# A change to a kernel

A Trainium2 kernel in raw Bass. Each change is traced through the code before it is run; then its result is given, and at the end why.

## The inputs

From the reference program:

~~~python
D_MODEL = 2048
BATCH = 1
SEQ = 512
DEPTH = 2
DEC_BATCH = 8
DEC_SEQ = 1
PAST_LEN = 512
PAGE_SIZE = 128
N_META = 16
NORM_EPS = 1e-6
POOL_WIDTH = D_MODEL // 2
POOL_WINDOWS = (2, 4, 8, 16)
POOL_GROUP = POOL_WIDTH // len(POOL_WINDOWS)
POOL_CTX = max(POOL_WINDOWS) - 1
ATTN_WIDTH = D_MODEL // 2
DA_HEADS = 8
DA_VDIM = ATTN_WIDTH // DA_HEADS
DA_QKDIM = DA_VDIM // 2
DA_SCALE = DA_QKDIM ** -0.5
ROT_DIM = DA_QKDIM // 4
ROPE_THETA = 500000.0
LAMBDA_INIT = 0.8 - 0.6 * math.exp(-0.3 * 0)
Q_BLOCK = 128
EVEN_SPLITS = [POOL_WIDTH, 2 * POOL_WIDTH, 2 * POOL_WIDTH + ATTN_WIDTH,
               2 * POOL_WIDTH + 2 * ATTN_WIDTH, 2 * POOL_WIDTH + 3 * ATTN_WIDTH]
EVEN_IN = 2 * POOL_WIDTH + 4 * ATTN_WIDTH
GLA_HEADS = 4
GLA_KW = D_MODEL // 2
GLA_VW = D_MODEL
GLA_KDIM = GLA_KW // GLA_HEADS
GLA_VDIM = GLA_VW // GLA_HEADS
GLA_RANK = 16
GLA_TAU = 16.0
GLA_CHUNK = 64
ODD_SPLITS = [GLA_KW, 2 * GLA_KW, 2 * GLA_KW + GLA_VW, 2 * GLA_KW + 2 * GLA_VW]
~~~

The reference program's inputs, by name, type and shape:

~~~text
x_prompt: float32 [1, 512, 2048]
x_sample: float32 [8, 1, 2048]
cache_k: float32 [40, 128, 8, 128]
cache_v: float32 [40, 128, 8, 128]
state_pool: float32 [8, 15, 1024]
state_gla: float32 [8, 4, 256, 512]
page_table: int32 [8, 4]
meta_tokens: float32 [16, 2048]
pre_norm_0: float32 [2048]
post_norm_0: float32 [2048]
w_in_0: float32 [2048, 6144]
pool_w_0: float32 [4, 256, 256]
pool_scale_0: float32 [1024]
lambda_q1_0: float32 [64]
lambda_k1_0: float32 [64]
lambda_q2_0: float32 [64]
lambda_k2_0: float32 [64]
subln_0: float32 [128]
w_out_0: float32 [2048, 2048]
pre_norm_1: float32 [2048]
post_norm_1: float32 [2048]
w_in_1: float32 [2048, 6160]
gla_wa2_1: float32 [16, 1024]
gla_ba_1: float32 [1024]
gla_norm_1: float32 [512]
w_out_1: float32 [2048, 2048]
~~~

## The kernel

This version passes the check below. Parts that the changes do not touch are left out, as marked.

~~~python
from contextlib import ExitStack
import numpy as np
import concourse.bass as bass
from concourse import mybir
F32 = mybir.dt.float32
F32R = mybir.dt.float32r
I32 = mybir.dt.int32
ALU = mybir.AluOpType
ACT = mybir.ActivationFunctionType
AX = mybir.AxisListType
P = 128
D = 2048
KT = D // P
HC = KT // 2
META, SEQ, NB = 16, 512, 8
TP = META + SEQ
T = TP + NB
TH = T // 2
TT = 4
TAIL = TP - TT * P
TB = T - TT * P
EPS = 1e-6
NH, PAIRS = 8, 4
PAGE, NPG = 128, 4
SCALE = 64 ** -0.5
LAM_INIT = 0.2
CTX = 15
GH, GK, GV, RANK, TAU = 4, 256, 512, 16, 16.0
SUB = 32
PRE0, POST0, PRE1, POST1, PSC, BA, GN, SUBG, SUBG8 = 0, 16, 32, 48, 64, 72, 80, 84, 85
C_U, C_PG, C_Q, C_K, C_V, C_AG = (1024 * i for i in range(6))
G_Q, G_K, G_V, G_G, G_LR = 0, 1024, 2048, 4096, 6144
KOFF = [0, 32, 96, 192]
# ... lines 34 to 40 stand in the diff
        for phase, names, times in phases:
            self.start[phase], self.names[phase] = start, list(names)
            start += len(names) * times
    def at(self, phase, name, i=0):
        names = self.names[phase]
        return self.sem, (i * len(names) + (self.start[phase] + names.index(name) + 1)) * self.by
    def before(self, phase, name, i=0):
# ... lines 48 to 54 left out
PAIR_PLAN = {
    2: "RQ0A RQ1A", 4: "RK0A RK1A", 5: "KT0A KT1A", 6: "RQ0B RQ1B",
    8: "RK0B RK1B S0A", 9: "KT0B KT1B S1A PT0A", 10: "VT0A VT1A S2A PT1A O0A", 11: "PT2A O1A S3A",
    12: "O2A S4A", 13: "PT3A PT4A", 14: "O3A O4A VT0B VT1B", 15: "SS0A SS1A",
    16: "S0B SG ST", 17: "PT0B S1B", 18: "PT1B O0B S2B", 19: "SD PT2B O1B S3B V0",
# ... lines 60 to 81 stand in the diff
N_OUT0 = len(PAIR_TILES) * PAIRS
N_LR = N_OUT0 + KT
N_HEAD = N_LR + 1
N_OUT1 = N_HEAD + len(HEAD_TILES) * GH
X_SPLIT = {"in0": 0, "out0": KT, "in1": 2 * KT, "out1": 3 * KT}
X_ORDER = {"in0": list(range(KT)), "out0": [0, 1, 2, 3, 4, 5, 8, 9, 10, 11, 12, 13, 6, 14, 15, 7],
           "in1": list(range(KT)), "out1": list(range(KT))}
def constants():
# ... lines 90 to 118 left out
    fold = (np.arange(P)[:, None] % 32 == np.arange(NB)[None, :]).astype(float)
    lower = np.concatenate([lower, fold], 1)
    return [np.ascontiguousarray(a, dtype=np.float32) for a in (both, first, lower)]
def build(nc, A, O, n_both, n_first, n_second):
    y_prompt, y_sample, k_prompt, v_prompt, pool_prompt, gla_prompt, k_sample, v_sample, pool_sample, gla_sample = O
    ctx = ExitStack()
    with ctx:
        def sb(name, shape, dt=F32, where=ctx):
            return where.enter_context(nc.sbuf_tensor(name, shape, dt))
        def sem(name):
            return ctx.enter_context(nc.semaphore(name))
# ... lines 130 to 140 left out
        cols = sb("cols", [P, 96])
# ... lines 142 to 144 left out
        stat = sb("stat", [P, 32])
        ident, ones = both[:, 0:P], both[:, P:2 * P]
# ... lines 147 to 150 left out
        score = ctx.enter_context(nc.psum_tensor("score", [P, 1024], F32))
# ... lines 152 to 173 left out
        s_fd, s_fa = sem("s_fd"), sem("s_fa")
        s_store = sem("s_store")
        full = Signal(s_full, [("pair", PAIR_JOBS, PAIRS), ("head", HEAD_JOBS, GH)])
        free_d = Signal(s_fd, [("credit", "ab", 1), ("pair", BY_DVE["pair"], PAIRS), ("head", BY_DVE["head"], GH)])
        free_a = Signal(s_fa, [("credit", "ab", 1), ("pair", BY_ACT["pair"], PAIRS), ("head", BY_ACT["head"], GH)])
# ... lines 179 to 184 left out
        def bank_of(phase, job):
            return scratch[JOBS[phase].index(job) % 2]
# ... lines 187 to 196 left out
            def link(self, ins):
                self.mark(ins)
                self.eng.wait_ge(self.sem, self.value())
# ... lines 200 to 211 left out
        ro_ready = sig("ro_ready", ("pair", ["A", "B", "s"], PAIRS), ("head", ["o"], GH))
# ... lines 213 to 227 left out
        chunks = [str(c) for c in range(5)]
# ... lines 229 to 231 left out
        ed_exp = sig("ed_exp", ("head", chunks[1:], GH))
        ed_ready = sig("ed_ready", ("head", chunks[1:], GH))
        s_c0, s_wa2, s_cols = sem("s_c0"), sem("s_wa2"), sem("s_cols")
        s_maskr = sem("s_maskr")
        s_vs, s_vb = sem("s_vs"), [sem("s_vb0"), sem("s_vb1")]
# ... lines 237 to 243 stand in the diff
        xin = [sb(f"xin{i}", [P, D], where=stage) for i in range(5)]
        rows = sb("rows", [85, P], where=stage)
        stage.close()
        stage = ExitStack()
# ... lines 248 to 287 left out
        sb1 = lambda name, shape, dt=F32: sb(name, shape, dt, stage)
# ... lines 289 to 294 left out
        fold = lower[:, P:P + NB]
        qd = sb1("qd", [P, 2, 32 * NB])
        srow = tef[:, 0:GV]
        lrT = sb1("lrT", [RANK, T])
        wa2 = sb1("wa2", [RANK, GK])
        gq = sb1("gq", [P, 2, T])
        gk = sb1("gk", [P, 2, T])
        gb = sb1("gb", [P, 2, T])
        gv = sb1("gv", [P, TT + 1, GV])
        eq = sb1("eq", [P, 2, P])
        ek = sb1("ek", [P, 2, KLEN])
        ed = sb1("ed", [P, 2, P])
        el = sb1("el", [P, 2, P])
        kd = sb1("kd", [P, GK])
# ... lines 309 to 314 stand in the diff
        eg = sb1("eg", [P, 2, NB])
        sst = [sb1(f"sst{i}", [P, 2, GV]) for i in range(2)]
        vb = [sb1(f"vb{i}", [P, GV]) for i in range(2)]
        stage.close()
        w_in0, w_out0, w_in1, w_out1 = A["w_in_0"], A["w_out_0"], A["w_in_1"], A["w_out_1"]
        eps, one = stat[:, 0:1], stat[:, 1:2]
        score2 = score[:].rearrange("p (b n) -> p b n", b=2)
# ... lines 322 to 324 left out
        def wchunk(w, col, kc, width=P):
            return w[kc * HC * P:(kc + 1) * HC * P, bass.ds(col, width)].rearrange("(k p) n -> p k n", p=P)
# ... lines 327 to 329 left out
        def head_col(i, s):
            kind, j = HEAD_TILES[i][0], int(HEAD_TILES[i][1])
# ... lines 332 to 342 left out
        def _(sp):
            def load(n, kc, w, col, width=P):
                src = wchunk(w, col, kc, width)
                sp.wait_ge(s_lo, 2 * n + kc + 1)
                sp.dma_start(wraw[:, kc, :, 0:width], src).then_inc(s_raw[kc], 16)
# ... lines 348 to 368 left out
            def pair(g, skip=0):
# ... lines 370 to 379 left out
                for c in range(skip, 24):
# ... lines 381 to 406 left out
                    if c == 14:
                        src = sn_dram[bass.ds(g, 1)].rearrange("o b (c e) -> (o b c) e", e=1)
                        sp.wait_ge(s_sns, g * 16 + 16)
                        sp.dma_start(small2[0:4 * NB, 40:41], src).then_inc(s_sn, 16)
# ... lines 411 to 451 left out
        def _(pool):
            def lo(c, slot, width=P):
                kc = slot % 2
# ... lines 455 to 457 left out
            def accumulate(r, j, k):
# ... lines 459 to 461 left out
                else:
                    pool.wait_ge(s_acc, (r - 1) * KT + k)
                    pool.tensor_tensor(acc[:], acc[:], sq_of[j], ALU.add).then_inc(s_acc, 1)
# ... lines 465 to 472 left out
            def out_proj(r, n0, i, par, last=False, narrow=False):
                n, slot = n0 + 2 * i + par, (2 * (n0 + par) + 2) % 4
                if not last:
                    for kc in range(2):
                        lo(2 * n + 2 + kc, slot + kc, RANK if narrow else P)
                if not (last or narrow):
                    accumulate(r, par, 2 * i + par)
            for par in range(2):
                out_proj(1, N_OUT0, 0, par)
            with pool.Fori(1, KT // 2 - 1) as i:
                for par in range(2):
                    out_proj(1, N_OUT0, i, par)
            out_proj(1, N_OUT0, KT // 2 - 1, 0)
            out_proj(1, N_OUT0, KT // 2 - 1, 1, narrow=True)
            for kc in range(2):
                lo(2 * N_HEAD + kc, (2 * N_HEAD + kc) % 4)
# ... lines 489 to 500 stand in the diff
                for par in range(2):
                    out_proj(3, N_OUT1, i, par)
            out_proj(3, N_OUT1, KT // 2 - 1, 0)
            out_proj(3, N_OUT1, KT // 2 - 1, 1, last=True)
        @block.scalar
        def _(act):
            chain = Chain(s_a, act)
            def split(n, kc, par, width=P):
                act.wait_ge(s_raw[kc], n * 16 + 16)
                act.wait_ge(s_tile, n + 1)
                act.activation(whi[:, 2 * par + kc, :, 0:width], wraw[:, kc, :, 0:width], ACT.Copy).then_inc(s_hi, 1)
            def square(r, j, k, src, ready=None):
                if not (isinstance(k, int) and r == 1 and k < 2):
                    act.wait_ge(s_acc, (r - 1) * KT + k - 1)
                act.activation(sq_of[j] if src.shape[1] == T else (tz, te)[j][:], src, ACT.Square).then_inc(s_sq, 1)
            def finish_rms(r):
                act.wait_ge(s_ss, r + 1)
                chain.link(act.activation(rstd[:], score2[:, :, 0:TH], ACT.Ln, scale=1.0 / D, bias=eps))
                act.activation(rstd[:], rstd[:], ACT.Exp, scale=-0.5).then_inc(s_rstd, 1)
# ... lines 520 to 526 left out
            act.sem_inc(s_fa, 2)
            for s_credit in (s_kout, s_qk, s_snr, *s_vout, s_uout, exp_done.sem, *s_sout, s_gout):
                act.sem_inc(s_credit, 1)
            squares = [x[:].rearrange("p k t -> p (k t)")[:, a:a + D] for x, a in ((xhi, 0), (xhi, D), (xhi, 2 * D), (xhi, 3 * D), (xlo, 0))]
            for i in range(1, 20, 2):
                tt, kq = TILE_ORDER[i // 4], i % 4
                w = P if tt < TT else TB
                if kq == 1:
                    act.wait_ge(s_xin[tt], 32 if tt in (0, 4) else 16)
                    act.activation(squares[tt][0:w], xin[tt][0:w, :], ACT.Square, accum_out=stat[0:w, 2 + tt:3 + tt]).then_inc(s_tok, 1)
# ... lines 537 to 545 left out
            for k in range(KT):
                act.activation(xhi[:, k, :], mix[:, k, :], ACT.Copy, scale=cols[:, PRE0 + k:PRE0 + k + 1]).then_inc(s_xhi, 1)
                if k == 2:
                    split(0, 1, 0)
                if k == 5:
                    act.wait_ge(s_tok, 5)
                    chain.link(act.activation(stat[:, 2:7], stat[:, 2:7], ACT.Ln, scale=1.0 / D, bias=eps))
                    act.activation(stat[:, 8:13], stat[:, 2:7], ACT.Exp, scale=-0.5).then_inc(s_tok, 1)
            act.wait_ge(s_lam, 1)
            act.activation(lam[:, 6:8], lam[:, 4:6], ACT.Exp).then_inc(s_lam, 1)
            def sigmoid(phase, name, n, i):
# ... lines 557 to 559 left out
                act.activation(te[:], te[:], ACT.Exp, scale=-1.0).then_inc(sigmoid_ready.sem, 1)
            def x_hi(stage, a, b):
                for i in range(a, b):
                    k = X_ORDER[stage][i]
                    if i == 0:
                        act.wait_ge(s_tile, (N_OUT0 if stage == "out0" else N_OUT1) + 2)
                        act.wait_ge(*(free_d.at("pair", "PO11", PAIRS - 2) if stage == "out0" else (s_head, GH - 1)))
                    if stage == "out0" and k == 6:
                        act.wait_ge(*free_d.at("pair", "PO01", PAIRS - 1))
                    if stage == "out0" and k == 7:
                        act.wait_ge(*free_d.at("pair", "PO11", PAIRS - 1))
# ... lines 571 to 574 left out
                    act.activation(xhi[:, k, :], mix[:, k, :], ACT.Copy).then_inc(s_xhi, 1)
            def pair(g, last=False):
                n0 = 12 * g
                def k_rows(hb):
                    h, x = 2 * g + hb, "AB"[hb]
                    act.wait_ge(*full.at("pair", "KT0" + x, g))
                    act.wait_ge(s_kout, 32 * g + (16 * hb + 1))
                    act.copy(ktok[:], bank_of("pair", "KT0" + x)[:].rearrange("p (t e) -> p t e", t=TT)).then_inc(s_fa, 1)
                    act.wait_ge(*full.at("pair", "KT1" + x, g))
                    act.wait_ge(s_qk, 96 * g + (48 * hb + 1))
                    act.wait_ge(s_snr, g + 1)
                    act.copy(qk_tok[0:TB, :, hb, :], bank_of("pair", "KT1" + x)[0:TB, 0:2 * P].rearrange("p (a e) -> p a e", a=2)).then_inc(s_fa, 1)
                    act.wait_ge(*free_a.at("pair", "KT1" + x, g))
# ... lines 588 to 591 left out
                def v_rows(hb):
                    h, x = 2 * g + hb, "AB"[hb]
                    act.wait_ge(s_vout[hb], 48 * g + 1)
                    act.wait_ge(*full.at("pair", "VT0" + x, g))
                    act.copy(vtok[hb][:, 0:TT, :], bank_of("pair", "VT0" + x)[:].rearrange("p (t e) -> p t e", t=TT)).then_inc(s_fa, 1)
                    act.wait_ge(*full.at("pair", "VT1" + x, g))
                    act.copy(vtok[hb][0:TB, TT, :], bank_of("pair", "VT1" + x)[0:TB, 0:P]).then_inc(s_fa, 1)
                    act.wait_ge(*free_a.at("pair", "VT1" + x, g))
# ... lines 600 to 602 left out
                def exps(t, hb):
                    act.wait_ge(*max_ready.at("pair", f"{t}{'AB'[hb]}", g))
                    if t < TT:
                        n = (t + 1) * P
                        for m in range(2):
                            last = act.activation(prob[:, m, 0:n], score2[:, m, 0:n], ACT.Exp, bias=small[:, 2 + m:3 + m],
                                                  scale=SCALE, accum_out=small[:, 4 + m:5 + m])
                    else:
                        last = act.activation(probw[0:2 * TAIL, 0:TP], score[0:2 * TAIL, 0:TP], ACT.Exp,
                                              bias=small[0:2 * TAIL, 2:3], scale=SCALE, accum_out=small[0:2 * TAIL, 4:5])
# ... lines 613 to 616 left out
                def o_rstd(hb):
                    x, half = "AB"[hb], TP // 2
                    for a in range(2):
                        act.wait_ge(*full.at("pair", f"SS{a}{x}", g))
                        act.activation(pd[:, a * half:(a + 1) * half], bank_of("pair", f"SS{a}{x}")[:, 0:half], ACT.Ln,
                                       scale=1.0 / P, bias=eps).then_inc(s_fa, 1)
                    act.wait_ge(*free_a.at("pair", f"SS1{x}", g))
                    act.activation(pd[:, 0:TP], pd[:, 0:TP], ACT.Exp, scale=-0.5).then_inc(ro_ready.sem, 1)
                for s in range(24):
# ... lines 626 to 642 left out
                    if s == 17:
                        act.wait_ge(*max_ready.at("pair", "s", g))
                        act.activation(sprob[:], sprob[:], ACT.Exp, bias=small2[0:32, 34:35], scale=SCALE, accum_out=small2[0:32, 35:36])
                        act.activation(small2[0:32, 36:37], small2[0:32, 40:41], ACT.Exp, bias=small2[0:32, 34:35], scale=SCALE).then_inc(exp_done.sem, 1)
                    if s == 21:
                        act.wait_ge(*full.at("pair", "UT", g))
                        act.wait_ge(s_uout, 32 * g + 1)
                        act.copy(utok[0:TB, :], bank_of("pair", "UT")[0:TB, 0:256]).then_inc(s_fa, 1)
                        act.wait_ge(*free_a.at("pair", "UT", g))
# ... lines 652 to 656 left out
                    if s == 23:
                        if last:
                            x_hi("out0", 0, 2)
                        act.wait_ge(*free_d.at("pair", "W", g))
                        act.activation(small2[:, 0:16], small[:, 32:48], ACT.Square).then_inc(osq_ready.sem, 1)
                        for a in range(2):
                            act.wait_ge(*full.at("pair", f"SS{a}B", g))
                            act.activation(pd[:, a * TP // 2:(a + 1) * TP // 2], bank_of("pair", f"SS{a}B")[:, 0:TP // 2], ACT.Ln,
                                           scale=1.0 / P, bias=eps).then_inc(s_fa, 1)
                        act.wait_ge(*full.at("pair", "SN", g))
                        act.activation(small2[:, 16:32], bank_of("pair", "SN")[:, 0:16], ACT.Ln, scale=1.0 / P, bias=eps).then_inc(s_fa, 1)
                        act.wait_ge(*free_a.at("pair", "SN", g))
                        act.activation(pd[:, 0:TP], pd[:, 0:TP], ACT.Exp, scale=-0.5).then_inc(ro_ready.sem, 1)
                        act.activation(small2[:, 16:32], small2[:, 16:32], ACT.Exp, scale=-0.5).then_inc(ro_ready.sem, 1)
# ... lines 671 to 703 left out
            for k in range(KT):
                act.wait_ge(s_hn, k + 1)
                act.dma_start(h_dram[1, k], mix[:, k, :]).then_inc(s_hst, 16)
                act.activation(xhi[:, k, :], mix[:, k, :], ACT.Copy, scale=cols[:, PRE1 + k:PRE1 + k + 1]).then_inc(s_xhi, 1)
# ... lines 708 to 711 left out
            def head(s, last_head=False):
                n0 = N_HEAD + 12 * s
                def decay_logs(j):
# ... lines 715 to 719 left out
                    act.activation(tef, tef, ACT.Ln, bias=one).then_inc(s_ga, 1)
                def decays(c):
                    c0, w = c * P, P if c < TT else TAIL
                    act.wait_ge(*dq_ready.at("head", str(c), s))
                    act.activation(eq[:, :, 0:w], eq[:, :, 0:w], ACT.Exp, scale=1.0 / TAU)
                    for j in range(2):
                        for i in range(4 if c < TT else 1):
                            m, ref = (SUB * (i + 1), 4 * c + i) if c < TT else (TAIL, 16)
                            act.activation(ek[:, j, KOFF[i]:KOFF[i] + m], gb[:, j, c0:c0 + m], ACT.Exp,
                                           scale=-1.0 / TAU, bias=refs[:, j, ref:ref + 1])
                        last = act.activation(el[:, j, 0:w], gb[:, j, c0:c0 + w], ACT.Exp, scale=-1.0 / TAU, bias=lastr[:, j, c:c + 1])
                    last.then_inc(dec_ready.sem, 1)
                def decay_start(c):
# ... lines 733 to 741 stand in the diff
                    act.wait_ge(*full.at("head", f"VT1{j}", s))
                    act.copy(gv[0:TB, TT, j * P:(j + 1) * P], bank_of("head", f"VT1{j}")[0:TB, 0:P]).then_inc(s_fa, 1)
                def fetch_s(b):
                    i = b % 2
                    act.wait_ge(s_so, 8 * s + b - 1) if b >= 2 else None
                    act.wait_ge(s_sout[i], 64 * s + (16 * (b // 2) + 1))
                    act.dma_start(sst[i][:], A["state_gla"][b, bass.ds(s, 1)].rearrange("o (j p) v -> p (o j) v", p=P)).then_inc(s_st[i], 16)
                    act.dma_start(vb[i][:], vs_dram[bass.ds(s, 1), b, :].to_broadcast([P, GV])).then_inc(s_vb[i], 16)
                def decay_s(b):
                    i = b % 2
                    act.wait_ge(s_st[i], 64 * s + 16 * (b // 2 + 1))
                    for j in range(2):
                        last = act.activation(sst[i][:, j, :], sst[i][:, j, :], ACT.Copy, scale=eg[:, j, b:b + 1])
# ... lines 755 to 759 left out
                for c in range(24):
# ... lines 761 to 764 left out
                    if c == 4:
                        act.wait_ge(s_refs, s + 1)
                        act.activation(elast[:], lastr[:], ACT.Exp)
                        act.activation(eg[:], gb[:, :, TP:T], ACT.Exp, scale=1.0 / TAU).then_inc(s_last, 1)
                    if c in (2, 4, 6, 8): v_rows((c - 2) // 2)
                    if c == 9:
                        act.wait_ge(*free_a.at("head", "VT13", s))
                        act.dma_start(vs_dram[bass.ds(s, 1)].rearrange("o b v -> (o b) v"), gv[TAIL:TB, TT, :]).then_inc(s_vs, 16)
# ... lines 773 to 784 left out
                    if c in (17, 19, 21, 23):
                        for b in (c - 17, c - 16):
                            store_s(b)
                        for b in (c - 15, c - 14) if c < 23 else ():
# ... lines 789 to 827 stand in the diff
                chain.leave(GH - 1)
            head(GH - 1, last_head=True)
            x_hi("out1", 7, KT)
            act.wait_ge(s_gout, 16 * GH + 1)
# ... lines 832 to 835 left out
            def turned_h(i):
# ... lines 837 to 840 left out
                act.copy(y_buffer(i)[0:w], pieces(i)[1][0:w].rearrange("p (k e) -> p k e", k=4)).then_inc(s_hc, 1)
# ... lines 842 to 844 left out
            chain.link(act.activation(stat[:, 2:7], score[:, 0:5], ACT.Ln, scale=1.0 / D, bias=eps))
            act.activation(stat[:, 8:13], stat[:, 2:7], ACT.Exp, scale=-0.5).then_inc(s_rstd, 1)
            for i in range(2, 20):
                turned_h(i)
        @block.tensor
        def _(pe):
            def matmul(out, lhsT, rhs, start=True, stop=True):
# ... lines 852 to 858 stand in the diff
                slot = 2 * par + kc
                for a in range(2):
                    for k in range(HC):
                        x = slice(a * TH, (a + 1) * TH)
                        kt = kc * HC + k
                        out = proj[par][:, a, 0:TH]
# ... lines 865 to 870 stand in the diff
                pe.wait_ge(s_evac, n + 1)
                for i, kt in enumerate(X_ORDER[stage]):
                    kc, k = kt // HC, kt % HC
                    if k == 0:
                        pe.wait_ge(s_lo, 2 * n + kc + 3)
                    pe.wait_ge(s_x, X_SPLIT[stage] + i + 1)
                    slot = 2 * par + kc
                    for a in range(2):
                        x = slice(a * TH, (a + 1) * TH)
                        out = proj[par][:, a, 0:TH]
# ... lines 881 to 914 left out
            def pair(g):
                n0 = 12 * g
                def job(name):
                    k = PAIR_JOBS.index(name)
                    prev = PAIR_JOBS[k - 2]
                    if k < 2:
                        pe.wait_ge(*freed_back("pair", prev, g))
                    else:
                        pe.wait_ge(*freed("pair", prev, g))
                    return scratch[k % 2]
                def done(last):
                    last.then_inc(s_full, 1)
                def run(op):
                    kind, x = op[:2], op[-1]
# ... lines 929 to 950 left out
                    if kind in ("RQ", "RK"):
                        a = int(op[2])
                        pe.wait_ge(s_c0, 96)
                        pe.wait_ge(s_evac, n0 + 2 * hb + (kind == "RK") + 3)
# ... lines 955 to 1026 left out
                    elif op[0] == "V":
                        i = int(op[1])
                        if i == 0:
                            pe.wait_ge(*free_d.at("pair", "SD", g))
# ... lines 1031 to 1038 left out
                    elif op == "W":
                        pe.wait_ge(*free_d.at("pair", "V1", g))
# ... lines 1041 to 1068 left out
            pe.wait_ge(*free_a.before("head", BY_ACT["head"][0], 0))
            pe.wait_ge(*free_d.before("head", BY_DVE["head"][0], 0))
            pe.wait_ge(s_lo, 2 * N_LR + 4)
            for k in range(KT):
# ... lines 1073 to 1087 left out
                for a in range(2):
                    x, out = slice(a * TH, (a + 1) * TH), proj[1][:, a, 0:TH]
# ... lines 1090 to 1093 left out
            pe.wait_ge(s_acc, 2 * KT)
            pe.sem_inc(s_ss, 1)
            def head(s):
# ... lines 1097 to 1103 stand in the diff
                        pe.wait_ge(*freed("head", prev, s))
# ... lines 1105 to 1110 stand in the diff
                        b = int(op[1])
                        pe.wait_ge(s_snew, 8 * s + b + 2)
                        for j in range(2):
                            for i in range(2):
                                r = 32 * (2 * j + i)
# ... lines 1116 to 1121 stand in the diff
                        j, a = int(op[1]), int(op[2])
                        pe.wait_ge(s_lr, 2)
                        pe.wait_ge(s_wa2, s * 16 + 16)
                        done(matmul(out[:, 0:TH], wa2[:, j * P:(j + 1) * P], lrT[:, a * TH:(a + 1) * TH]))
                    elif kind == "VT":
# ... lines 1127 to 1133 left out
                        done(last)
                    elif kind == "SK":
                        c = int(op[2])
                        pe.wait_ge(*fac_ready.at("head", str(c), s))
                        for i in range(4 if c < TT else 1):
                            m, w = (SUB * (i + 1), SUB) if c < TT else (TAIL, TAIL)
                            for j in range(2):
                                matmul(out[0:m, SUB * i:SUB * i + w], ek[:, j, KOFF[i]:KOFF[i] + m], eq[:, j, SUB * i:SUB * i + w],
                                       start=j == 0, stop=j == 1)
                        w = P if c < TT else TAIL
# ... lines 1144 to 1184 stand in the diff
                head(s)
            out_proj(N_OUT1, "out1")
            pe.wait_ge(s_zero, 1)
            def token_sums(src, start):
                for tt in range(TT + 1):
                    w = P if tt < TT else TB
                    last = matmul(score[0:w, tt:tt + 1], src[:, tt * P:tt * P + w], ones[:, 0:1], start=start and tt == 0, stop=not start)
# ... lines 1192 to 1220 left out
        def _(dve):
            chain = Chain(s_vc, dve)
            link = chain.link
            def evac(n, par, dst, scale=None):
# ... lines 1225 to 1228 left out
                else:
                    dve.scalar_tensor_tensor(out=dst, in0=src, scalar=scale, in1=rstd[:], op0=ALU.mult, op1=ALU.mult).then_inc(s_evac, 1)
                dve.wait_ge(s_evac, n + 3)
            def x_lo(stage, a, b, scale_col=None):
                for i in range(a, b):
                    k = X_ORDER[stage][i]
                    dve.wait_ge(s_xhi, X_SPLIT[stage] + i + 1)
                    if scale_col is None:
                        dve.tensor_tensor(xlo[:, k, :], mix[:, k, :], xhi[:, k, :].bitcast(F32), ALU.subtract).then_inc(s_x, 1)
                    else:
                        dve.scalar_tensor_tensor(out=xlo[:, k, :], in0=mix[:, k, :], scalar=cols[:, scale_col + k:scale_col + k + 1],
                                                 in1=xhi[:, k, :].bitcast(F32), op0=ALU.mult, op1=ALU.subtract).then_inc(s_x, 1)
            dve.sem_inc(s_evac, 2)
            dve.sem_inc(s_fd, 2)
# ... lines 1243 to 1245 left out
            for i in list(range(0, 12, 2)) + list(range(12, 20)):
# ... lines 1247 to 1251 left out
                if i == 4:
                    dve.wait_ge(s_v, 1)
                    link(dve.tensor_copy(cols[:, 0:85], banks[7][:, 0:85]))
                    dve.tensor_scalar(cols[:, SUBG8:SUBG8 + 1], cols[:, SUBG:SUBG + 1], 1.0 - LAM_INIT, None, ALU.mult).then_inc(s_cols, 1)
# ... lines 1256 to 1259 left out
            dve.tensor_reduce(lam[:, 4:6], lam4[:, 0:3:2, :], AX.X, ALU.add).then_inc(s_lam, 1)
# ... lines 1261 to 1532 left out
            def head(s, last_head=False):
# ... lines 1534 to 1542 left out
                        dve.tensor_scalar(gb[:, j, a * TH:(a + 1) * TH], bank_of("head", f"G{j}{a}")[:, 0:TH],
                                          ba_col(s, j), None, ALU.add).then_inc(s_fd, 1)
# ... lines 1545 to 1572 left out
                def factors(c):
                    c0, w = c * P, P if c < TT else TAIL
                    dve.wait_ge(*dec_ready.at("head", str(c), s))
# ... lines 1576 to 1582 left out
                def query_decay(c):
                    c0, w = c * P, P if c < TT else TAIL
                    dve.wait_ge(*ed_exp.at("head", str(c), s))
                    dve.tensor_tensor(ed[:, :, 0:w], ed[:, :, 0:w], gq[:, :, c0:c0 + w], ALU.mult).then_inc(ed_ready.sem, 1)
                def masked(c):
                    w = P if c < TT else TAIL
                    src = bank_of("head", f"SK{c}")
                    dve.wait_ge(*full.at("head", f"SK{c}", s))
# ... lines 1591 to 1594 left out
                    dve.tensor_copy(kd[0:w, :], src[0:w, P:3 * P]).then_inc(s_fd, 1)
                def update(c):
                    for j in range(2):
                        dve.wait_ge(*full.at("head", f"SU{c}{j}", s))
                        src = bank_of("head", f"SU{c}{j}")
                        if c == 0:
                            dve.tensor_copy(state[:, j, :], src[:]).then_inc(s_fd, 1)
                        else:
                            dve.scalar_tensor_tensor(out=state[:, j, :], in0=state[:, j, :], scalar=elast[:, j, c:c + 1], in1=src[:],
                                                     op0=ALU.mult, op1=ALU.add).then_inc(s_fd, 1)
# ... lines 1605 to 1612 left out
                for c in range(24):
                    tile, done_tile = c // 2, c % 2 == 1
                    kind = HEAD_TILES[tile]
                    if done_tile:
                        par = (1 + tile) % 2
                        if kind[0] == "q": evac(n0 + tile, par, two(gq, int(kind[1])), 1.0 / TAU)
                        elif kind[0] == "k": evac(n0 + tile, par, two(gk, int(kind[1])))
                        else:
                            if kind in ("v1", "v2", "v3"):
                                dve.wait_ge(*full.at("head", f"VT1{int(kind[1]) - 1}", s))
                            if kind == "g0":
                                dve.wait_ge(*full.at("head", "VT13", s))
# ... lines 1625 to 1644 left out
                    if 17 <= c < 22:
                        k = c - 17
                        if k == 0:
                            dve.wait_ge(s_last, s + 1)
                            dve.wait_ge(s_gout, 16 * s + 1)
# ... lines 1650 to 1653 left out
                        if k < 3:
                            distances(k + 2)
                    if 17 <= c < 20: factors(c - 15)
                    if c in (18, 20, 22): gate((c - 18) // 2)
# ... lines 1658 to 1684 stand in the diff
                            dve.sem_inc(s_mix, 1)
                            x_lo("out1", 7 + v, 8 + v)
                last.then_inc(s_head, 1)
                dve.wait_ge(s_head, s + 1)
            with dve.Fori(0, GH - 1) as s:
                chain.enter(s, HEAD_LINKS)
                head(s)
                chain.leave(GH - 1)
            head(GH - 1, last_head=True)
            dve.sem_inc(s_mix, 1)
            x_lo("out1", 10, KT)
            dve.memset(score[:, 0:5], 0.0).then_inc(s_zero, 1)
            out_stage(3, N_OUT1, POST1)
            dve.wait_ge(s_rstd, 4)
            for i in range(20):
# ... lines 1700 to 1704 left out
                dve.scalar_tensor_tensor(out=y_buffer(i)[0:w], in0=y[0:w].rearrange("p (k e) -> p k e", k=4), scalar=stat[0:w, 8 + tt:9 + tt],
                                         in1=y_buffer(i)[0:w], op0=ALU.mult, op1=ALU.add).then_inc(s_res, 1)
# ... lines 1707 to 1727 left out
~~~

## The check

Each version is built for the chip and then run in the instruction-level simulator with its race detector on. The run must end, and the outputs must be finite and agree with the reference within bounds. A version can fail by a data race, a semaphore race, a deadlock, NaN or inf, wrong values, a read of memory that it has not written, or a refusal by the build. The simulator fills memory that was never written with NaN and refuses most reads of bytes that still belong to an earlier tile.

## Change 1, to the kernel above

~~~diff
--- before.py
+++ after.py
@@ -34,7 +34,6 @@
 KLEN = 320
 PHYS = 40
 TILE_ORDER = [0, 4, 1, 2, 3]
-SS_COLS = [(0, TP // 2), (TP // 2, TP), (TP, T)]
 class Signal:
     def __init__(self, sem, phases, by=1):
         self.sem, self.by, self.start, self.names, start = sem, by, {}, {}, 0
@@ -60,22 +59,22 @@
     20: "O2B S4B UT", 21: "PT3B PT4B", 22: "O3B O4B V1",
     23: "W SS0B SS1B PO00 PO01 SN PO10 PO11",
 }
-HEAD_LINKS = 14
-PAIR_LINKS_ACT, HEAD_LINKS_ACT = 8, 12
+HEAD_LINKS = 10
+PAIR_LINKS_ACT, HEAD_LINKS_ACT = 8, 30
 HEAD_TILES = ["v0", "v1", "v2", "v3", "q0", "q1", "k0", "k1", "g0", "g1", "g2", "g3"]
 HEAD_PLAN = {
     1: "G00 G01", 2: "G10 G11 VT00 VT10", 4: "VT01 VT11", 6: "VT02 VT12", 8: "VT03 VT13",
-    16: "SK0 B0", 17: "OC0 SU00 SU01 SK1", 18: "OC1 SU10 SU11 B2 SK2",
-    19: "OC2 SU20 SU21 SK3", 20: "OC3 SU30 SU31 B4 SK4", 21: "OC4 SU40 SU41",
-    22: "B6", 23: "SO SS0 SS1 SS2",
+    16: "SK0 B0", 17: "OC0 SU00 SU01 SK1", 18: "TR0 OC1 SU10 SU11 B2 SK2",
+    19: "TR1 OC2 SU20 SU21 SK3", 20: "TR2 OC3 SU30 SU31 B4 SK4", 21: "TR3 OC4 SU40 SU41",
+    22: "TR4 B6", 23: "TR5",
 }
 PAIR_OPS = [x for s in range(24) for x in PAIR_PLAN.get(s, "").split()]
 HEAD_OPS = [x for s in range(24) for x in HEAD_PLAN.get(s, "").split()]
 PAIR_JOBS = [x for x in PAIR_OPS if x not in [f"S{t}{h}" for t in range(5) for h in "AB"]]
-HEAD_JOBS = [x for x in HEAD_OPS if x[0] != "B"]
+HEAD_JOBS = [x for x in HEAD_OPS if x[0] != "B" and x[:2] != "OC"]
 JOBS = {"pair": PAIR_JOBS, "head": HEAD_JOBS}
 BY_ACT = {"pair": [j for j in PAIR_JOBS if j[:2] in ("KT", "VT", "SS", "UT", "SN")],
-          "head": [j for j in HEAD_JOBS if j[:2] in ("VT", "OC", "SS")]}
+          "head": [j for j in HEAD_JOBS if j[:2] in ("VT", "TR")]}
 BY_DVE = {p: [j for j in JOBS[p] if j not in BY_ACT[p]] for p in JOBS}
 ATTN = [f"{t}A" for t in range(5)] + ["0B", "1B", "s"] + [f"{t}B" for t in range(2, 5)]
 SCORES = [x for x in ATTN if x != "s"]
@@ -237,7 +236,7 @@
         s_st, s_sdec, s_snew = [sem("s_st0"), sem("s_st1")], sem("s_sdec"), sem("s_snew")
         s_so = sem("s_so")
         s_sout = [sem("s_sout0"), sem("s_sout1")]
-        s_gout, s_gsq, s_gadd, s_gadd2 = sem("s_gout"), sem("s_gsq"), sem("s_gadd"), sem("s_gadd2")
+        s_gout, s_otok, s_orow = sem("s_gout"), sem("s_otok"), sem("s_orow")
         s_srow = sem("s_srow")
         s_head = sem("s_head")
         stage = ExitStack()
@@ -309,6 +308,7 @@
         st = sb1("st", [P, P])
         state = sb1("state", [P, 2, GV])
         og = sb1("og", [P, 4, T])
+        orow = sb1("orow", [P, GV])
         refs = sb1("refs", [P, 2, 17])
         lastr = sb1("lastr", [P, 2, 5])
         elast = sb1("elast", [P, 2, 5])
@@ -489,12 +489,6 @@
             with pool.Fori(0, GH) as s:
                 for c in range(24):
                     lo(24 * s + 2 * N_HEAD + c + 2, (2 * N_HEAD + c + 2) % 4)
-                    if c == 22:
-                        pool.wait_ge(s_gsq, 2 * s + 1)
-                        for x, y in ((gq[:, 0, 0:TP], gq[:, 1, 0:TP]), (gk[:, 0, 0:TP], gk[:, 1, 0:TP])):
-                            pool.tensor_tensor(x, x, y, ALU.add).then_inc(s_gadd, 1)
-                        pool.wait_ge(s_gadd, 3 * s + 2)
-                        pool.tensor_tensor(gq[:, 0, 0:TP], gq[:, 0, 0:TP], gk[:, 0, 0:TP], ALU.add).then_inc(s_gadd, 1)
             for par in range(2):
                 out_proj(3, N_OUT1, 0, par)
             with pool.Fori(1, KT // 2 - 1) as i:
@@ -733,9 +727,17 @@
                     c0, w = c * P, P if c < TT else TAIL
                     act.activation(ed[:, :, 0:w], gb[:, :, c0:c0 + w], ACT.Exp, scale=1.0 / TAU).then_inc(ed_exp.sem, 1)
                 def o_rows(c):
-                    c0, w = c * P, P if c < TT else TAIL
-                    act.wait_ge(*full.at("head", f"OC{c}", s))
-                    act.copy(og[:, :, c0:c0 + w], bank_of("head", f"OC{c}")[:, 0:4 * w].rearrange("p (v t) -> p v t", v=4)).then_inc(s_fa, 1)
+                    c0, w = (c * P if c <= TT else TP), P if c < TT else (TAIL if c == TT else NB)
+                    act.wait_ge(*full.at("head", f"TR{c}", s))
+                    act.copy(og[:, :, c0:c0 + w], bank_of("head", f"TR{c}")[:, 0:4 * w].rearrange("p (v t) -> p v t", v=4)).then_inc(s_fa, 1)
+                def token_rows(c):
+                    w = P if c < TT else (TAIL if c == TT else NB)
+                    o, total, root = score[0:w, GV:2 * GV], stat[0:w, 16 + c:17 + c], stat[0:w, 24 + c:25 + c]
+                    act.wait_ge(s_otok, 6 * s + c + 1)
+                    chain.link(act.activation(orow[0:w], o, ACT.Square, accum_out=total))
+                    chain.link(act.activation(root, total, ACT.Ln, scale=1.0 / GV, bias=eps[0:w]))
+                    chain.link(act.activation(root, root, ACT.Exp, scale=-0.5))
+                    act.activation(orow[0:w], o, ACT.Copy, scale=root).then_inc(s_orow, 1)
                 def v_rows(j):
                     act.wait_ge(*full.at("head", f"VT0{j}", s))
                     act.copy(gv[:, 0:TT, j * P:(j + 1) * P], bank_of("head", f"VT0{j}")[:].rearrange("p (t e) -> p t e", t=TT)).then_inc(s_fa, 1)
@@ -789,39 +791,27 @@
                             fetch_s(b)
                     if c in (18, 20, 22): sigmoid("head", f"g{(c - 18) // 2}", n0 + 8 + (c - 18) // 2, s)
                     if 17 <= c < 22:
-                        o_rows(c - 17)
+                        if c > 17:
+                            o_rows(c - 18)
                         if c < 21:
+                            act.wait_ge(s_otok, 6 * s + c - 16)
                             decay_start(c - 16)
+                        token_rows(c - 17)
                         if c < 20:
                             decays(c - 15)
                     if c == 22:
+                        o_rows(TT)
                         act.wait_ge(*free_d.at("head", "SU41", s))
                         act.dma_start(gla_prompt[0, bass.ds(s, 1)].rearrange("o (j p) v -> p (o j) v", p=P), state[:]).then_inc(s_gout, 16)
-                        act.wait_ge(s_so, 8 * s + 8)
-                        for v in range(4):
-                            last = act.activation((gq, gk)[v // 2][:, v % 2, 0:TP], og[:, v, 0:TP], ACT.Square)
-                        last.then_inc(s_gsq, 1)
+                token_rows(TT + 1)
                 if last_head:
                     x_hi("out1", 0, 2)
-                act.wait_ge(*free_d.at("head", "SO", s))
-                for v in range(4):
-                    last = act.activation((gq, gk)[v // 2][:, v % 2, TP:T], og[:, v, TP:T], ACT.Square)
-                last.then_inc(s_gsq, 1)
-                r = ek[:].rearrange("p j t -> p (j t)")[:, 0:T]
-                def norm_log(a):
-                    lo_t, hi_t = SS_COLS[a]
-                    act.wait_ge(*full.at("head", f"SS{a}", s))
-                    act.activation(r[:, lo_t:hi_t], bank_of("head", f"SS{a}")[:, 0:hi_t - lo_t], ACT.Ln, scale=1.0 / GV, bias=eps).then_inc(s_fa, 1)
-                norm_log(0)
-                norm_log(1)
+                o_rows(TT + 1)
                 if last_head:
                     x_hi("out1", 2, 5)
                 sigmoid("head", "g3", n0 + 11, s)
                 if last_head:
                     x_hi("out1", 5, 7)
-                norm_log(2)
-                act.wait_ge(*free_a.at("head", "SS2", s))
-                act.activation(r, r, ACT.Exp, scale=-0.5).then_inc(ro_ready.sem, 1)
             with act.Fori(0, GH - 1) as s:
                 chain.enter(s, HEAD_LINKS_ACT)
                 head(s)
@@ -852,7 +842,7 @@
                 return pe.matmul(out, lhsT, rhs, start=start, stop=stop, skip_group_check=True)
             def transpose(out, x):
                 return pe.transpose(out, x, ident[0:x.shape[0], 0:x.shape[0]])
-            def chunk(n, par, kc):
+            def chunk(n, par, kc, between=None):
                 if kc == 0:
                     pe.wait_ge(s_evac, n + 1)
                 pe.wait_ge(s_lo, 2 * n + kc + 3)
@@ -865,6 +855,8 @@
                         matmul(out, wlo[:, slot, k, :], xhi[:, kt, x], start=kt == 0, stop=False)
                         matmul(out, whi[:, slot, k, :], xlo[:, kt, x], start=False, stop=False)
                         last = matmul(out, whi[:, slot, k, :], xhi[:, kt, x], start=False, stop=kt == KT - 1)
+                    if a == 0 and between:
+                        between()
                 if kc == 1:
                     last.then_inc(s_tile, 1)
             def first_tile(n, par, stage):
@@ -1097,7 +1089,7 @@
                 n0 = N_HEAD + 12 * s
                 def job(name):
                     k = HEAD_JOBS.index(name)
-                    prev = HEAD_JOBS[k - 2]
+                    prev = HEAD_JOBS[k - 2] if k > 1 else HEAD_JOBS[-1 - k]
                     if k < 2:
                         pe.wait_ge(*freed_back("head", prev, s))
                     else:
@@ -1105,6 +1097,23 @@
                     return scratch[k % 2]
                 def done(last):
                     last.then_inc(s_full, 1)
+                def token_outputs(c):
+                    w = P if c < TT else TAIL
+                    pe.wait_ge(*free_d.at("head", f"SK{c}", s))
+                    pe.wait_ge(*free_a.at("head", "VT13", s))
+                    if 6 * s + c:
+                        pe.wait_ge(s_orow, 6 * s + c)
+                    o = score[0:w, GV:2 * GV]
+                    if c:
+                        pe.wait_ge(*ed_ready.at("head", str(c), s))
+                        pe.wait_ge(*free_d.at("head", f"SU{c - 1}1", s))
+                        for j in range(2):
+                            matmul(o, ed[:, j, 0:w], state[:, j, :], start=j == 0, stop=False)
+                    matmul(o, st[0:w, 0:w], gv[0:w, c, :], start=c == 0, stop=True).then_inc(s_otok, 1)
+                def sample_outputs():
+                    pe.wait_ge(s_srow, s + 1)
+                    pe.wait_ge(s_orow, 6 * s + TT + 1)
+                    matmul(score[0:NB, GV:2 * GV], fold, srow).then_inc(s_otok, 1)
                 def run(op):
                     kind = op[:2]
                     if op[0] == "B":
@@ -1116,6 +1125,9 @@
                                 last = matmul(score[r:r + 32, 0:GV], qd[:, j, 32 * (b + i):32 * (b + i + 1)], sst[i][:, j, :],
                                               start=b == 0, stop=b == NB - 2)
                         last.then_inc(s_so, 2)
+                        return
+                    if kind == "OC":
+                        token_outputs(int(op[2]))
                         return
                     out = job(op)
                     if op[0] == "G":
@@ -1144,41 +1156,21 @@
                         for j in range(2):
                             last = transpose(out[0:w, P * (j + 1):P * (j + 2)], el[:, j, 0:w])
                         done(last)
-                    elif kind == "OC":
+                    elif kind == "TR":
                         c = int(op[2])
-                        w = P if c < TT else TAIL
-                        pe.wait_ge(*free_d.at("head", f"SK{c}", s))
-                        pe.wait_ge(*free_a.at("head", "VT13", s))
-                        if c:
-                            pe.wait_ge(*ed_ready.at("head", str(c), s))
-                            pe.wait_ge(*free_d.at("head", f"SU{c - 1}1", s))
+                        w = P if c < TT else (TAIL if c == TT else NB)
+                        pe.wait_ge(s_orow, 6 * s + c + 1)
                         for v in range(4):
-                            o, vc = out[:, v * w:(v + 1) * w], slice(v * P, (v + 1) * P)
-                            if c:
-                                for j in range(2):
-                                    matmul(o, state[:, j, vc], ed[:, j, 0:w], start=j == 0, stop=False)
-                            last = matmul(o, gv[0:w, c, vc], st[0:w, 0:w], start=c == 0, stop=True)
+                            last = transpose(out[:, v * w:(v + 1) * w], orow[0:w, v * P:(v + 1) * P])
                         done(last)
                     elif kind == "SU":
                         c, j = int(op[2]), int(op[3])
                         w = P if c < TT else TAIL
                         done(matmul(out[:, 0:GV], kd[0:w, j * P:(j + 1) * P], gv[0:w, c, :]))
-                    elif op == "SO":
-                        pe.wait_ge(s_srow, s + 1)
-                        for v in range(4):
-                            last = matmul(out[:, v * NB:(v + 1) * NB], srow[:, v * P:(v + 1) * P], fold)
-                        done(last)
-                    elif kind == "SS":
-                        lo_t, hi_t = SS_COLS[int(op[2])]
-                        if op == "SS2":
-                            pe.wait_ge(s_gadd2, 2 * s + 2)
-                        else:
-                            pe.wait_ge(s_gadd, 3 * s + 3)
-                        done(matmul(out[:, 0:hi_t - lo_t], ones, gq[:, 0, lo_t:hi_t]))
                     else:
                         raise ValueError(op)
                 for c in range(2 if s == 0 else 0, 24):
-                    chunk(n0 + c // 2, (1 + c // 2) % 2, c % 2)
+                    chunk(n0 + c // 2, (1 + c // 2) % 2, c % 2, sample_outputs if c == 23 else None)
                     for op in (HEAD_PLAN.get(1, "") + " " if s == 0 and c == 2 else "").split() + HEAD_PLAN.get(c, "").split():
                         run(op)
             for s in range(GH):
@@ -1658,27 +1650,15 @@
                     if c == 22:
                         dve.wait_ge(s_so, 8 * s + 8)
                         dve.tensor_copy(srow, score[:, 0:GV]).then_inc(s_srow, 1)
-                    if c == 23:
-                        dve.wait_ge(*full.at("head", "SO", s))
-                        dve.wait_ge(*free_a.at("head", "OC4", s))
-                        dve.tensor_copy(og[:, :, TP:T], bank_of("head", "SO")[:, 0:4 * NB].rearrange("p (v b) -> p v b", v=4)).then_inc(s_fd, 1)
                 if last_head:
-                    x_lo("out1", 0, 2)
-                dve.wait_ge(s_gsq, 2 * s + 2)
-                dve.tensor_tensor(gq[:, :, TP:T], gq[:, :, TP:T], gk[:, :, TP:T], ALU.add).then_inc(s_gadd2, 1)
-                dve.wait_ge(s_gadd2, 2 * s + 1)
-                dve.tensor_tensor(gq[:, 0, TP:T], gq[:, 0, TP:T], gq[:, 1, TP:T], ALU.add).then_inc(s_gadd2, 1)
-                if last_head:
-                    x_lo("out1", 2, 5)
+                    x_lo("out1", 0, 5)
                 gate(3)
                 if last_head:
                     x_lo("out1", 5, 7)
-                dve.wait_ge(*ro_ready.at("head", "o", s))
-                r = ek[:].rearrange("p j t -> p (j t)")[:, 0:T]
+                dve.wait_ge(*free_a.at("head", f"TR{TT + 1}", s))
                 for v in range(4):
-                    link(dve.scalar_tensor_tensor(out=og[:, v, :], in0=og[:, v, :], scalar=cols[:, GN + v:GN + v + 1], in1=r, op0=ALU.mult, op1=ALU.mult))
                     m = tile_at(mix, 4 * s + v)
-                    last = dve.tensor_tensor(m, m, og[:, v, :], ALU.mult)
+                    last = dve.scalar_tensor_tensor(out=m, in0=og[:, v, :], scalar=cols[:, GN + v:GN + v + 1], in1=m, op0=ALU.mult, op1=ALU.mult)
                     if v < 3:
                         link(last)
                         if last_head:
~~~

### Trace

1. Hunks in order.
- Constants: `SS_COLS` goes; `HEAD_LINKS` 14→10, `HEAD_LINKS_ACT` 12→30; `HEAD_PLAN` loses SO/SS and gains TR0..TR5; OC leaves `HEAD_JOBS`; TR joins `BY_ACT`.
- Semaphores: `s_gsq`, `s_gadd`, `s_gadd2` replaced by `s_otok`, `s_orow`.
- SBUF: `orow` [128, 512] added.
- Pool: sums over gq/gk removed.
- Scalar engine: `o_rows` reads TR banks; `token_rows` uses `score[0:w, GV:2*GV]`, `stat` columns 16..21 and 24..29, `orow`; the tail of the head is rewritten.
- Tensor engine: `between` in `chunk`; `job` picks another `prev`; `token_outputs`, `sample_outputs`, TR transposes; SO and SS removed.
- Vector engine: SO copy, square sums and rstd multiply removed; one fused multiply remains.

2. Job rotation. The new list: G00 G01 G10 G11 (0..3), eight VT (4..11), SK0 12, SU00 13, SU01 14, SK1 15, TR0 16, SU10 17, SU11 18, SK2 19, TR1 20, SU20 21, SU21 22, SK3 23, TR2 24, SU30 25, SU31 26, SK4 27, TR3 28, SU40 29, SU41 30, TR4 31, TR5 32. That is 33, an odd count. Does job 0 of the next head follow the right bank owner? Slot 0 was last held by TR5 (32), slot 1 by TR4 (31). `HEAD_JOBS[-1 - k]` gives TR5 for k=0 and TR4 for k=1, which matches `index % 2` in `bank_of`. For head 0, the two `before("head", ...)` waits ahead of the loop cover all pair releases.

3. Release order. `s_fa` takes VT00..VT13 from `v_rows` at c=2,4,6,8, then TR0..TR3 at c=18..21, TR4 at c=22 and TR5 in the tail: 14, in list order. `BY_DVE["head"]` is the old order without its last member SO, whose copy and increment are removed. `s_full` gets one increment per job; OC increments `s_otok` and returns before `job(op)`.

4. Link counts. `token_rows` has three `chain.link` calls, called for c=0..5: 18, and 12+18=30. The vector tail loses four links on `og` and keeps `link(last)` for v<3: 14−4=10. Both counts agree.

5. Score bank 1. OC writes `score[0:w, 512:1024]`, one 2 KiB bank; B writes columns 0:512. Can the tensor engine write OC(c+1) while the scalar engine reads OC(c)? OC(c+1) waits `s_orow >= 6*s + c + 1`, raised by the last read in `token_rows(c)`. First trip (s=0, c=0) skips the wait, but `free_a.at("head","VT13",0)` comes after the scalar engine's earlier `finish_rms` read of score. Next head c=0: waits 6s+6, raised by `token_rows(5)`. `sample_outputs` waits 6s+5. After the last head, TR5 waits 6s+6 before `out_proj`. No overlap remains.

6. Accumulation bits. For c=0 the only matmul has `start=True`; for c>0, j=0 starts and the others add. The Trainium skill's PSUM page says such a start clears the bank over the written quadrants, and no other group is open in bank 1. `sample_outputs` sits between halves of `chunk` but uses a bank other than `proj`, so that open group keeps its bits.

7. Algebra. Old: out[v,t] = Σ gv[k,v]·st[k,t]. New with lhsT=`st`, rhs=`gv`: out[t,v], the transpose. `ed` as lhsT and `state` as rhs likewise. `fold` as lhsT [128,8] with `srow` [128,512] gives [8,512]. Row sum of squares over 512, Ln with 1/GV and eps, Exp −0.5: the same norm along v. TR returns [128,w] per v; c0 is 512, w=16 for c=4, and c0=528, w=8 for c=5. All 536 columns of `og` are written. Operands are legal: `root` is a [w,1] scale, M≤128, N=512.

8. `orow` and `stat`. Square writes `orow` and the total; a link; Ln; a link; Exp; a link; Copy rewrites `orow` and raises `s_orow`. Does `token_rows(c+1)` overwrite `orow` under TR c? The scalar engine runs `o_rows(0)` before `token_rows(1)` at c=18, likewise to c=21; `o_rows(4)` at c=22 precedes `token_rows(5)`; `o_rows(5)` closes the head. Each waits for `s_full` of that TR. The stat columns end at 29 of 32 and do not meet 0,1,2:7,8:13.

9. Waits that left. `act.wait_ge(s_so, 8*s+8)` guarded `sst`, which B6 reads and `fetch_s(0)` of the next head overwrites. Now `token_rows(5)` waits `s_otok` 6s+6; that matmul waits `s_srow`, which follows the vector engine's `s_so >= 8*s+8`. The order survives transitively. `srow` is a view of `tef`: if that shares `te`, sigmoid g3 must follow the read of `srow`; `token_rows(5)` comes first, so it does. `ed`: `decay_start(c-16)` waits `s_otok` 6s+c−16; at c=18 this is 6s+2, meaning OC1 has read `ed`. `state` and `st` are rewritten after SU or SK fills, which follow OC in the tensor queue, and `kd` after SK fills, which follow the SU matmuls that read it; that skill's TensorE page has matmuls complete in program order.

10. Deadlock. At c=17 the scalar engine waits OC0, needing SK0 freed, then does decay_start(1), token_rows(0), decays(2). PE at 18: TR0 needs `s_orow` 6s+1 and SU01 freed; OC1 needs `ed_ready` 1; SU11 needs `o_rows(0)`, which the scalar engine reaches at c=18 before waiting for OC1. Middle trip, PE 20: SU31 needs TR2 freed by `o_rows(2)` at c=20, where formerly it needed OC3's release at the same step. At 21, SU41 needs `o_rows(3)` at c=21. At 22, TR4 needs token_rows(4), and B6 follows. In chunk 23 the stall waits for `s_srow` from vector c=22, which needs B6 and gate 2, not chunk 23. TR5 needs SU41 freed and token_rows(5). No edge returns to a waiting engine.

11. Vector tail. `x_lo("out1", 0, 5)` now waits for `x_hi` 2..5, which follow `o_rows(5)`; TR5 needs nothing from the vector engine after c=22, so it does not block. Gate 3's write of tile 4s+3 is read at v=3, after three links. `og` is read after `free_a` TR5, the last of six writes. The next head's `o_rows(0)` is far behind vector work of that head, such as `dq_ready`.

12. Unseen. Space grows by 2 KiB per partition in the stage that holds `og` and `orow`; the total cannot be formed. Left-out lines might still name `SS_COLS` or an OC job; that cannot be seen. No printed line does, and the credit list does not name the removed semaphores.

13. Weighing. The riskiest new access is the tensor engine's rewrite of score bank 1 while the scalar engine reads it; `pe.wait_ge(s_orow, 6 * s + c)` closes it. The odd job count is met by `HEAD_JOBS[-1 - k]`. No fault is found in the printed lines; residual risk is space or an unseen reference. The forecast is a pass.

Verdict before the run: it passes the check (chance of passing: 83 in 100).

### Result

The version passed the check. It also gave the right result on a Trainium2 chip.

## Why change 1 passed

A near version failed with a data race:

~~~text
RaceCondition: Single-core race (core 0)
WRITE(ed) without proper synchronization with prior op READ(ed) which is PE instruction #8087, but this WRITE is only synchronized with PE instructions through #8086.
Prior Instruction I-14341 :  PE Matmult wait:S[s_fd]>=161 out=[dt.float32@score_set+512:[[1024, 128], [1, 512]]] in=[dt.float32@state_set:[[1024, 128], [1, 512]], dt.float32@ed_set:[[256, 128], [1, 128]]] start_tensor_calc=True stop_tensor_calc=False tile_size=(128, 128) tile_position=(0, 0) 
[cut]
~~~

From that version to this one:

~~~diff
--- before.py
+++ after.py
@@ -795,4 +795,5 @@
                             o_rows(c - 18)
                         if c < 21:
+                            act.wait_ge(s_otok, 6 * s + c - 16)
                             decay_start(c - 16)
                         token_rows(c - 17)
@@ -1089,5 +1090,5 @@
                 def job(name):
                     k = HEAD_JOBS.index(name)
-                    prev = HEAD_JOBS[k - 2]
+                    prev = HEAD_JOBS[k - 2] if k > 1 else HEAD_JOBS[-1 - k]
                     if k < 2:
                         pe.wait_ge(*freed_back("head", prev, s))
~~~

The easiest place to break is `ed`. The kernel before the change ran `o_rows(c - 17)` ahead of `decay_start(c - 16)`, and its wait on OC meant that the tensor engine had finished the `ed` reads of chunk c−17. After the change `o_rows(c - 18)` waits only for the earlier TR. At c=18 that is TR0, and the plan `TR0 OC1` puts TR0 before OC1, so the wait does not cover OC1.

`act.wait_ge(s_otok, 6 * s + c - 16)` restores the order: at c=18 it needs 6s+2, which OC1's last matmul raises. Only then does `decay_start(2)` overwrite `ed`.

The near version lacks that line. The other line that differs, `prev`, changes only the bank waits of a head's first two jobs. Its message reports a write of `ed` against PE #8087, a matmul of `state` and `ed` into `score` at +512 that starts and does not stop: the j=0 matmul of `token_outputs` for c=1 of head 0. The write was ordered only through #8086, the instruction just before, which fits the last transpose of the preceding TR. The message prints the writer only as WRITE(ed); `decay_start` is likely, because the added wait stands in front of it. The c follows from `S[s_fd]>=161` in the message: 2 credits, 4 times 38 pair releases and the first 7 head releases end at SU01 of head 0, for which OC1 waits.

The rule comes from code and message: a wait on a semaphore covers only the work up to its increment.

The trace in hindsight. Step 9 decided it: it set `decay_start(c-16)` against `s_otok` 6s+c−16, got 6s+2 at c=18 and read that as OC1 finished, which is what the near version lacked. Step 13 named score bank 1 as the riskiest access; the near run failed on `ed` instead. Recounted: 33 jobs, links 30 and 10, 14 scalar releases and 536 columns all hold. Step 5's first trip rests on the left-out call of `finish_rms`, step 9's remark on `srow` on the left-out `tef`, and step 11 on the left-out `gate`. The pass settles step 12's doubts about space and leftover names; the chip run also gave the right result.

To carry over. When a copy-out that also ordered a buffer's readers is moved behind a later job, check for each buffer rewritten after it that some wait still covers the last matmul reading that buffer.
